# A change to a kernel

A Trainium2 kernel in raw Bass. Each change is traced through the code before it is run; then its result is given, and at the end why.

## The inputs

From the reference program:

~~~python
D_MODEL = 1024
BATCH = 1
SEQ = 512
DEPTH = 2
DEC_BATCH = 8
DEC_SEQ = 1
PAST_LEN = 4096
PAGE_SIZE = 128
MLA_HEADS = 8
Q_RANK = 384
KV_RANK = 256
NOPE_DIM = 64
ROPE_DIM = 32
V_DIM = 64
MLA_WIDTH = MLA_HEADS * V_DIM
ROPE_THETA = 10000.0
Q_BLOCK = 128
GMLP_GROUPS = 8
GMLP_CHUNK = 128
GMLP_WIDTH = 512
GMLP_GDIM = GMLP_WIDTH // GMLP_GROUPS
GLA_HEADS = 4
GLA_DK = 64
GLA_DV = 128
GLA_KW = GLA_HEADS * GLA_DK
GLA_VW = GLA_HEADS * GLA_DV
GLA_GATE_RANK = 16
GLA_TAU = 16.0
GLA_CHUNK = 64
N_BRANCH = 3
D_FF = ((8 * D_MODEL // 3 + 255) // 256) * 256
IN_SPLITS = (Q_RANK, KV_RANK, ROPE_DIM, GMLP_WIDTH, GMLP_WIDTH, GLA_KW, GLA_KW, GLA_VW,
             GLA_GATE_RANK, GLA_VW, N_BRANCH * D_MODEL)
D_IN = sum(IN_SPLITS)
kernel_name = 'hybrid_mla_gmlp_gla_decoder_step'
~~~

The reference program's inputs, by name, type and shape:

~~~text
x_prompt: float32 [1, 512, 1024]
x_sample: float32 [8, 1, 1024]
cache_ckv: float32 [2, 320, 128, 256]
cache_krope: float32 [2, 320, 128, 32]
state_gla: float32 [2, 8, 4, 64, 128]
page_table: int32 [8, 32]
g_mix: float32 [2, 1024]
w_in: float32 [2, 1024, 6320]
g_q: float32 [2, 384]
w_uq: float32 [2, 384, 8, 96]
g_kv: float32 [2, 256]
w_uk: float32 [2, 256, 8, 64]
w_uv: float32 [2, 256, 8, 64]
g_v: float32 [2, 512]
b_v: float32 [2, 512]
w_s: float32 [2, 8, 128, 128]
b_s: float32 [2, 8, 128]
w_a2: float32 [2, 16, 256]
b_a: float32 [2, 256]
g_gla: float32 [2, 128]
w_pa: float32 [2, 512, 1024]
w_pb: float32 [2, 512, 1024]
w_pc: float32 [2, 512, 1024]
w_o: float32 [2, 1024, 1024]
g_ffn: float32 [2, 1024]
w_gu: float32 [2, 1024, 5632]
w_down: float32 [2, 2816, 1024]
g_final: float32 [1024]
~~~

## The kernel

This version passes the check below. Parts that the changes do not touch are left out, as marked.

~~~python
import numpy as np
from contextlib import ExitStack
import concourse.bass as bass
from concourse import mybir
F32, F32R, BF16, I32 = mybir.dt.float32, mybir.dt.float32r, mybir.dt.bfloat16, mybir.dt.int32
ALU, ACT, AX = mybir.AluOpType, mybir.ActivationFunctionType, mybir.AxisListType
D, TP, TS, DEPTH, DEC = 1024, 512, 8, 2, 8
T, HT = TP + TS, (TP + TS) // 2
KD = D // 128
PAGE, NPG = 128, 32
H, QR, KVR, NOPE, ROPE = 8, 384, 256, 64, 32
GW, GH, GV = 512, 4, 128
DFF = 2816
KF = DFF // 128
C_Q, C_KV, C_KR, C_U, C_V = 0, 384, 640, 672, 1184
C_GQ, C_GK, C_GV, C_GA, C_GG, C_GATE = 1696, 1952, 2208, 2720, 2736, 3248
SC = float((NOPE + ROPE) ** -0.5)
NEG = -1e30
LEVELS = [16, 8, 4, 2, 1, 32, 64]
POFF = {3: 0, 0: 512, 2: 640, 1: 1024}
TOFF = {0: 0, 1: 512, 3: 896, 2: 1024}
G_MIX, G_Q, G_KV, G_V, B_V, B_A, G_GLA, G_FFN, G_FIN = 0, 8, 11, 13, 17, 21, 23, 24, 32
# ... lines 23 to 39 stand in the diff
    inv = np.power(np.float32(10000.0), -np.arange(16, dtype=np.float32) * np.float32(2.0) / np.float32(32.0)).astype(np.float32)
    ang = (pos[None, :] * inv[:, None]).astype(np.float32)
    cos, sin = np.cos(ang), np.sin(ang)
    cos2, sin2 = np.concatenate([cos, cos]), np.concatenate([-sin, sin])
    one = np.ones((64, T), np.float32)
    rot = np.concatenate([one, cos2, sin2, cos2, sin2, one, cos2, cos2, cos2, cos2, sin2, sin2, sin2, sin2])
    rot = rot.reshape(4, 128, T).transpose(1, 0, 2).reshape(128, 4 * T)
    i = np.arange(128)
    ident = np.eye(128)
# ... lines 49 to 77 left out
def host_slab(name, v, l):
# ... lines 79 to 103 left out
    if name == "ga":
# ... lines 105 to 126 left out
def laid_out(v):
# ... lines 128 to 140 left out
    uk = v["w_uk"].reshape(DEPTH, KVR, 4, 128).transpose(0, 2, 3, 1)
# ... lines 142 to 161 left out
    def mark(self, key, event=None, by=1):
        sem = self.sem(key)
        self.count[key] += by
        self.last = (key, self.count[key])
        if event is not None:
            layer = -1 if event.split()[0] in ("raw", "whi", "wlo") else self.layer
            assert (layer, event) not in self.at, event
            self.at[layer, event] = self.last
        return sem, by
    def same(self, event, other):
        self.at[self.layer, event] = self.at[self.layer, other]
    def upto(self, event, layer=None):
        if not self.known:
            return self.sem("pages_loaded"), 16
        layer = self.layer if layer is None else layer
        key, value = self.known[layer, event] if (layer, event) in self.known else self.known[-1, event]
        return self.sem(key), value
# ... lines 179 to 181 left out
def plan():
    groups, slabs, narrow = [], [], set()
    def lin(*names):
        for n in names:
            groups.append(n)
            slabs.append((n, n))
    lin("ckv0")
    groups.append("n1")
    lin("ckv1", "krA")
    groups.append("nkv")
    lin("krB", "cq0", "cq1", "cq2")
    groups.extend(["nq", "v01", "v23", "smpT"])
# ... lines 194 to 197 left out
    def scores(h):
        groups.extend([f"s{h}a", f"s{h}b"])
    lin("v0", "q0", "q1")
    key(0)
    lin("v1")
    scores(0)
    lin("q2", "v2")
    for h in range(8):
# ... lines 206 to 210 left out
        if h in PROMPT_FILLERS:
            lin(PROMPT_FILLERS[h])
        else:
            groups.extend({4: ["bm"], 5: ["ql"], 7: ["bv", "Sn"]}[h])
# ... lines 215 to 217 left out
        if h + 3 < 8:
            lin(f"q{h + 3}")
    groups.extend(["K0", "o7"])
    wide = len(groups)
    for n, name in enumerate(KEY_FILLERS):
        lin(name)
        groups.extend(f"K{w // 4}" for w in range(KEY_START[n], KEY_START[n + 1]) if w % 4 == 0)
        if n == 2:
            groups.extend(["vt01", "vt23"])
        if n == 4:
            groups.extend([f"mx{i}" for i in range(4)])
    groups.extend(["at", "as"])
    lin("g10")
    groups.extend(["pn", "pt0n", "O"])
    for c in range(8):
        if c < 7:
            groups.append(f"pt{c + 1}n")
# ... lines 235 to 240 stand in the diff
    lin("g01")
    between = (["oh", "Ks0"], ["P00", "Us0"], ["Ks1", "g02", "os0"], ["P01", "Us1"], ["g03", "os1"], ["P02"], ["g04"])
    for n, names in enumerate(between):
        groups.extend([f"L{2 * n}", f"L{2 * n + 1}"])
        for name in names:
            (lin if name[0] in "gP" else groups.append)(name)
    groups.extend(["Kt0", "Kt1"])
    lin("P03")
    groups.extend(["U0", "U1"])
    lin("g05")
    groups.append("oc0")
    lin("P04")
    groups.extend(["no00", "no01", "oc1"])
    lin("g06")
    groups.extend(["no10", "no11"])
    lin("P05", "g07", "P06", "P07", "g20", "g21")
    for m in range(8):
        lin(f"P2{m}")
        if m < 6:
            lin(f"g2{m + 2}")
    lin(*[f"wo{m}" for m in range(8)])
    for f in range(KF):
        lin(f"gt{f}")
        if f == 0:
            groups.append("n2")
        lin(f"up{f}")
    for m in range(8):
        groups.append(f"dn{m}")
        slabs.extend((f"dn{m}{i}", f"dn{m}") for i in range(3))
# ... lines 270 to 281 left out
def places(groups, narrow):
    at, before, held, turn = {}, {}, {}, 0
    first, used = {}, [-3, -3, -2, -2, -4, -4, -1, -1]
    for n, g in enumerate(groups):
# ... lines 286 to 289 left out
        elif g in ("pn", "O"):
# ... lines 291 to 295 left out
        elif g in ("mx1", "mx3"):
# ... lines 297 to 310 left out
        before[g] = sorted({held[b] for b in banks if b in held}, key=groups.index)
# ... lines 312 to 328 left out
def trunk(nc, a, known):
    groups, slabs, narrow = plan()
    first_bank, before, ahead = places(groups, narrow)
    si = {n: i for i, (n, _) in enumerate(slabs)}
    NS = len(slabs)
    stack = ExitStack()
    with stack:
        S = Signals(nc, stack, known)
        mark, upto, own = S.mark, S.upto, S.own
        cursor = [(nc.sbuf_base + 31) // 32 * 32]
        top = [0]
        def sb(name, shape, dt=F32):
            size = int(np.prod(shape[1:])) * mybir.dt.size(dt)
            t = nc.alloc_sbuf_tensor_at(name, shape, dt, offset=cursor[0])
            cursor[0] += (size + 31) // 32 * 32
            top[0] = max(top[0], cursor[0])
            return t
        x_at = cursor[0]
        xT = sb("xT", [128, KD, T])
        hh, hl = sb("hh", [128, KD, T], F32R), sb("hl", [128, KD, T], F32R)
        raw_at = cursor[0]
        raw = [sb(f"raw{i}", [128, 1024]) for i in range(RAW_RING)]
        cursor[0] = raw_at
# ... lines 352 to 357 left out
        var, rs0, rs = sb("var", [128, T]), sb("rs0", [128, T]), sb("rs", [128, T])
# ... lines 359 to 369 left out
        cursor[0] = x_at
        brh[1], brl[1] = sb("hbh", [128, 4, T], F32R), sb("hbl", [128, 4, T], F32R)
        cursor[0] = x_at
        brh[0], brl[0] = sb("hah", [128, 4, T], F32R), sb("hal", [128, 4, T], F32R)
        cursor[0] = fixed
        oa = sb("oa", [128, 4, TP])
        kx_most = sb("kx_most", [128, 7, KCOL])
        mix_at = fixed + 16640
        cursor[0] = mix_at
        macc = sb("macc", [128, KD, T])
        after_acc = cursor[0]
        cursor[0] = mix_at
# ... lines 382 to 388 left out
        cursor[0] = after_acc
# ... lines 390 to 415 left out
        cursor[0] = mix_at
        wukT = sb("wukT", [128, 4, 2, 128])
        cursor[0] = mix_at + 4160
        kx_last = sb("kx_last", [128, 1, KCOL])
        cursor[0] = mix_at + 6240
        vtok = sb("vtok", [128, 4, 512])
        assert cursor[0] <= after_acc
        cursor[0] = tail_at
        wsT = sb("wsT", [128, 8, 128])
        bsb, w00 = sb("bsb", [128, 4, 128]), sb("w00", [128, 4])
        cursor[0] = tail_at
# ... lines 427 to 429 left out
        cursor[0] = sample_at
        wuvf = sb("wuvf", [128, 2, 512])
        Oacc, OT = sb("Oacc", [128, KVR]), sb("OT", [128, 2, 128])
        assert cursor[0] <= queries_at
        cursor[0] = queries_at
        qlz = sb("qlz", [128, 6, DEC, 32])
        ring_at = cursor[0]
        kpg = [sb(f"kpg{i}", [128, 4, 2, KCOL]) for i in range(K_SLOTS)]
        after_ring = cursor[0]
        assert ring_at + 4 * 8 * KCOL <= after_queries and cursor[0] <= after_heads
        cursor[0] = ring_at
        vpg = [sb(f"vpg{i}", [128, 4, KVR]) for i in range(V_SLOTS)]
        pT = [sb("pT0", [128, 4, 128])]
        pTn = sb("pTn", [8, 128])
        assert cursor[0] <= after_ring
        cursor[0] = queries_at
# ... lines 446 to 451 stand in the diff
        pT.append(sb("pT1", [128, 4, 128]))
        ysm = sb("ysm", [128, 4, TS])
        sgs = [sb(f"sg{i}", [128, 2, T]) for i in range(2)]
        ga = sb("ga", [17, T])
        efs, ebl = sb("efs", [128, 2, TS]), sb("ebl", [128, 2, 4])
        mxs, lc = sb("mxs", [128, 9]), sb("lc", [128, 9])
        nms, rec = sb("nms", [128, 2]), sb("rec", [128, 4])
        wa2 = sb("wa2", [17, 256])
        zsm = sb("zsm", [128, 2, 2 * TS])
        assert cursor[0] <= tail_at, (cursor[0], tail_at)
        cursor[0] = fixed
# ... lines 463 to 465 left out
        assert cursor[0] <= mix_at
        cursor[0] = after_acc
        brh[2], brl[2] = sb("hch", [128, 4, T], F32R), sb("hcl", [128, 4, T], F32R)
        after_c = cursor[0]
        cursor[0] = sq_at
        ztok, stok = sb("ztok", [128, 4, 256]), sb("stok", [128, 4, 256])
        assert cursor[0] <= var_at
        cursor[0] = sq_at
        kvs = sb("kvs", [8, 3, 128])
        cursor[0] = var_at
        bts = [sb(f"bt{p}", [128, TP]) for p in range(2)]
        assert cursor[0] <= var_at + 4160
        cursor[0] = queries_at
        S0, S1 = sb("S0", [128, DEC, 128]), sb("S1", [128, DEC, 128])
        assert cursor[0] <= after_c
        cursor[0] = after_c
# ... lines 482 to 489 left out
        cursor[0] = after_ring
# ... lines 491 to 496 left out
        cursor[0] = ring_at + 4 * 1024 * V_SLOTS
        assert after_c + 5 * 4096 <= cursor[0]
        Salls = [sb("Sall0", [128, 5, 128])]
        cursor[0] = after_ring
        Salls.append(sb("Sall1", [128, 5, 128]))
        cursor[0] = mix_at
        mh = sb("mh", [128, KD, T], F32R)
        cursor[0] = after_c
        ml = sb("ml", [128, KD, T], F32R)
        cursor[0] = fixed
# ... lines 507 to 512 left out
        def pair(g, n=HT):
            s = first_bank[g]
            return PS[:, s:s + 2, 0:n]
        def halves(ap):
            return ap.rearrange("p (a b) -> p a b", a=2)
# ... lines 518 to 524 left out
        def wait_slab_used(eng, who, i):
# ... lines 526 to 528 left out
            eng.wait_ge(*upto(f"pe {last}" if is_last else f"read {name}", l))
# ... lines 530 to 554 left out
        def _(dve):
# ... lines 556 to 558 left out
            def weights(i):
                while split[0] <= min(max(S.layer, 0) * NS + i + AHEAD, DEPTH * NS - 1):
                    k = split[0]
                    n = slab_columns(slabs[k % NS][0])
                    s = k % RAW_RING
                    dve.wait_ge(*upto(f"whi {k}"))
                    dve.tensor_tensor(wl[s][:, 0:n], raw[s][:, 0:n], wh[k % W_RING][:, 0:n].bitcast(F32), ALU.subtract).then_inc(*mark("w_low_ready", f"wlo {k}"))
                    split[0] += 1
# ... lines 567 to 572 left out
            def rsqrt(c, width, eps, out):
                dve.wait_ge(*upto(f"pe {c}"))
                dve.wait_ge(*own())
                dve.tensor_scalar(halves(var[:, :]), pair(c), 1.0 / width, eps, ALU.mult, ALU.add).then_inc(*mark("var_ready", f"free {c}"))
# ... lines 577 to 603 left out
            def evac(g, dst, src, e=None):
                dve.wait_ge(*upto(f"pe {g}"))
                dve.tensor_copy(dst, src).then_inc(*mark("dve_evac", e or f"free {g}"))
# ... lines 607 to 619 left out
            for k in range(8):
                dve.wait_ge(*upto(f"x in {k}"))
                y = scaled_row(xT, k, G_MIX, "h", -1)
                if prev is not None:
                    lo(f"h{k - 1}", [(hl[:, k - 1, :], prev[:, :], hh[:, k - 1, :])])
# ... lines 625 to 627 left out
            lo("h7", [(hl[:, 7, :], prev[:, :], hh[:, 7, :])])
# ... lines 629 to 634 left out
            for l in range(DEPTH):
                S.enter(l)
                def low_rank(n, dst):
                    weights(si[n])
                    dve.wait_ge(*upto(f"pe {n}"))
                    dve.tensor_tensor(halves(dst), pair(n), halves(rs[:, :]), ALU.mult).then_inc(*mark("dve_evac", f"free {n}"))
                weights(si["ckv0"])
                rsqrt("n1", D, 1e-6, rs)
# ... lines 643 to 647 left out
                dve.tensor_tensor(halves(krt[:, :]), pair("krA"), halves(rotk[:, 0, :]), ALU.mult).then_inc(*mark("dve_evac", "free krA"))
                rsqrt("nkv", KVR, 1e-6, var)
# ... lines 650 to 652 left out
                dve.tensor_tensor(halves(krot[:, :]), pair("krB"), halves(rotk[:, 1, :]), ALU.mult).then_inc(*mark("dve_evac", "free krB"))
# ... lines 654 to 658 left out
                dve.tensor_tensor(krot[:, :], krot[:, :], rs[:, :], ALU.mult).then_inc(*mark("value_ready", "krot"))
# ... lines 660 to 665 left out
                for i, g in enumerate(("v01", "v23")):
                    lo(g, [(vl[:, 2 * i:2 * i + 2, :], pair(g, 512), vh[:, 2 * i:2 * i + 2, :])])
# ... lines 668 to 671 left out
                dve.tensor_copy(smp[0:8, 256:288], bank("smpT")[0:8, 256 + 64:256 + 96]).then_inc(*mark("dve_evac", "free smpT"))
                dve.tensor_copy(kn[:, 0:2, :], ckvf[:, :, TP:T])
                dve.tensor_copy(kn[:, 2, :], krot[:, TP:T]).then_inc(*mark("dve_evac", "kn"))
                normed(3, lambda k: cqf[:, k, :], G_Q, cqh, cql, "cqn")
                def queries(h):
# ... lines 677 to 680 left out
                    dve.tensor_tensor(halves(y[:, :]), pair(f"q{h}"), halves(rot[:, e, :]), ALU.mult).then_inc(*mark("value_ready", f"y q{h}"))
                    dve.wait_ge(*upto(f"y q{h}"))
                    dve.wait_ge(*own())
                    dve.tensor_copy(qsf[:, h, :], y[:, TP:T]).then_inc(*mark("dve_evac", f"qs {h}"))
# ... lines 685 to 713 left out
                def turned(h, half):
                    if half == "a":
                        lo(f"pt{h}a", [(PTl[:, 0:1024].rearrange("p (a b) -> p a b", a=2), pair(f"pt{h}a", 512),
# ... lines 717 to 719 left out
                def centred():
                    dve.wait_ge(*upto("pe bm"))
                    dve.wait_ge(*upto("v summed"))
                    for i in range(4):
                        ins = dve.scalar_tensor_tensor(halves(vf[:, i, :]), pair("bm"), -1.0 / GW, halves(vf[:, i, :]),
                                                       ALU.mult, ALU.add)
                        ins.then_inc(*mark("value_ready", f"vc {i}" if i < 3 else "free bm"))
                def latent_queries():
# ... lines 728 to 738 left out
                    ins.then_inc(*mark("dve_evac", "free ql"))
# ... lines 740 to 748 left out
                for h in range(8):
# ... lines 750 to 763 left out
                    elif h == 7:
                        dve.wait_ge(*upto("pe Sn"))
                        dve.tensor_tensor(sn8[:, :], bank("Sn")[:, 0:8], newm[:, 0:8], ALU.add).then_inc(*mark("dve_evac", "free Sn"))
# ... lines 767 to 779 left out
                def key_maximum(n):
                    dve.wait_ge(*upto(f"free K{n}"))
                    dve.tensor_reduce(mxs[:, n:n + 1], scs[:, 512 * n:512 * n + 512], AX.X, ALU.max).then_inc(*mark("dve_evac", f"max K{n}"))
                def spatial():
                    dve.wait_ge(*upto("u scaled"))
                    pend = []
                    for i in range(4):
# ... lines 787 to 791 left out
                        dve.tensor_tensor(y[:, 0:TP].rearrange("p (c t) -> p c t", c=4),
                                          bank(f"mx{i}").rearrange("p (c t) -> p c t", c=4),
                                          bsb[:, i, :].unsqueeze(1).broadcast_to([128, 4, 128]), ALU.add).then_inc(*mark("dve_evac", f"free mx{i}"))
# ... lines 795 to 801 left out
                for n, name in enumerate(KEY_FILLERS):
# ... lines 803 to 807 left out
                    if name == "ga":
                        dve.memset(ga[:, :], 1.0).then_inc(*mark("dve_step"))
                        dve.wait_ge(*own())
                        dve.wait_ge(*upto("pe ga"))
                        dve.tensor_tensor(halves(ga[0:16, :]), pair("ga")[0:16], halves(rs[0:16, :]), ALU.mult).then_inc(*mark("dve_evac", "free ga"))
                    elif name[:2] == "gq":
                        dve.wait_ge(*upto("ha kept"))
                        dve.wait_ge(*upto(f"pe {name}"))
                        dve.scalar_tensor_tensor(halves(gqs[int(name[2])][:, :]), pair(name), 0.125, halves(rs[:, :]), ALU.mult, ALU.mult).then_inc(*mark("dve_evac", f"free {name}"))
                    else:
                        p, e = int(name[2]), int(name[-1])
                        if name == "gv00":
                            dve.wait_ge(*upto("read K11"))
                        dst = {"gk": gks[p][:, :], "gv": gvs[p][:, e, :], "gg": sgs[p][:, e, :]}[name[:2]]
                        dve.wait_ge(*upto(f"pe {name}"))
                        dve.tensor_tensor(halves(dst), pair(name), halves(rs[:, :]), ALU.mult).then_inc(*mark("dve_evac", f"free {name}"))
                    if n == 3:
                        dve.wait_ge(*upto("act uf"))
                        for i in range(4):
                            ins = dve.tensor_tensor(uf[:, i, :], uf[:, i, :], rs[:, :], ALU.mult)
                        ins.then_inc(*mark("dve_step", "u scaled"))
                    if n == 2:
                        dve.wait_ge(*upto("out ckv"))
                        dve.wait_ge(*upto("out kr"))
                        for k, g in enumerate(("vt01", "vt23")):
                            evac(g, vtok[:, 2 * k:2 * k + 2, :], pair(g, 512))
# ... lines 834 to 839 left out
                def gate(j, m):
# ... lines 841 to 844 left out
                    dve.tensor_tensor(halves(gsig[m % 2][:, :]), pair(f"g{j}{m}"), halves(rs[:, :]), ALU.mult).then_inc(*mark("gate_scaled", f"gate {j}{m}"))
                def merged(j, m):
                    dve.wait_ge(*upto(f"sig {j}{m}"))
                    dve.wait_ge(*upto(f"pe P{j}{m}"))
                    if j == 1:
                        dve.tensor_tensor(halves(macc[:, m, :]), pair(f"P1{m}"), halves(gsig[m % 2][:, :]), ALU.mult).then_inc(*mark("dve_evac", f"free P1{m}"))
                        return
                    dve.wait_ge(*own())
                    dve.tensor_tensor(halves(gtmp[:, :]), pair(f"P{j}{m}"), halves(gsig[m % 2][:, :]), ALU.mult).then_inc(*mark("dve_evac", f"free P{j}{m}"))
# ... lines 854 to 857 left out
                dve.tensor_scalar(ztok[:, :, :].rearrange("p (a c) d -> p a (c d)", a=2), pair("at", 512), 0.0, None, ALU.min).then_inc(*mark("value_ready", "zmin"))
# ... lines 859 to 892 left out
                for c in range(8):
                    if c:
                        gate(1, c)
                    if c < 7:
                        if c:
                            dve.wait_ge(*upto(f"read V{8 * c - 1}"))
# ... lines 899 to 910 left out
                        for i in range(3):
                            difference(i)
                    if c == 6:
                        dve.wait_ge(*upto("pe pt6n"))
                        for i in range(2):
                            decayed(i)
                            difference(i + 3)
                    if c == 7:
                        for i in (2, 3):
# ... lines 920 to 925 stand in the diff
                dve.tensor_reduce(rec[:, 0:1], lc[:, :], AX.X, ALU.add).then_inc(*mark("dve_step"))
                dve.wait_ge(*own())
                dve.reciprocal(rec[:, 1:2], rec[:, 0:1]).then_inc(*mark("dve_step"))
                dve.wait_ge(*own())
                dve.tensor_scalar(rec[:, 2:4], newm[:, 8:10], rec[:, 1:2], None, ALU.mult).then_inc(*mark("dve_step"))
                dve.wait_ge(*own())
                dve.wait_ge(*upto("pe O"))
                dve.tensor_scalar(Oacc[:, :], bank("O")[:, 0:256], rec[:, 2:3], None, ALU.mult).then_inc(*mark("dve_step"))
                dve.wait_ge(*own())
                dve.scalar_tensor_tensor(Oacc[:, :], bank("O")[:, 256:512], rec[:, 3:4], Oacc[:, :], ALU.mult, ALU.add).then_inc(*mark("dve_evac", "free O"))
                def sample_output():
# ... lines 937 to 941 left out
                    ins.then_inc(*mark("dve_evac", "free oh"))
                    lo("ysm", [(brl[0][:, :, TP:T], ysm[:, :, :], brh[0][:, :, TP:T])])
                def sample_state(p):
# ... lines 945 to 953 left out
                    ins.then_inc(*mark("dve_evac", f"free Us{p}"))
# ... lines 955 to 960 left out
                def near(i):
# ... lines 962 to 964 left out
                    dve.copy_predicated(ATd[p][:, :, :, :], lev[:, n, :].bitcast(I32).unsqueeze(1).unsqueeze(1).broadcast_to([128, 2, 4, 32]),
                                        pair(f"L{i}", 128).rearrange("p a (c t) -> p a c t", c=4)).then_inc(*mark("dve_evac", f"free L{i}"))
# ... lines 967 to 970 left out
                for p in range(2):
                    dve.wait_ge(*upto(f"pe D{p}"))
                    dve.tensor_tensor(ATd[p][:, :, :, :], pair(f"D{p}", 128).rearrange("p a (c t) -> p a c t", c=4),
                                      lev[:, 5, :].unsqueeze(1).unsqueeze(1).broadcast_to([128, 2, 4, 32]), ALU.mult).then_inc(*mark("dve_evac", f"free D{p}"))
# ... lines 975 to 1013 left out
                for p in range(2):
# ... lines 1015 to 1024 left out
                    ins.then_inc(*mark("dve_evac", f"free U{p}"))
                def head_variances(p):
                    for e in range(2):
                        dve.wait_ge(*upto(f"pe no{p}{e}"))
                        dve.tensor_scalar(halves(hv[e][:, :]), pair(f"no{p}{e}"), 1.0 / GV, 1e-6, ALU.mult, ALU.add).then_inc(*mark("var_ready", f"free no{p}{e}"))
# ... lines 1030 to 1039 left out
                def head_output(p, e):
# ... lines 1041 to 1047 left out
                    dve.tensor_tensor(y[:, :], y[:, :], sgs[p][:, e, :], ALU.mult).then_inc(*mark("value_ready", f"y hc{p}{e}"))
# ... lines 1049 to 1091 left out
                def gather(c, m):
                    if 2 <= m < 8:
                        dve.wait_ge(*upto(f"square {c}{m - 1}"))
                        dve.wait_ge(*own())
                        dve.tensor_tensor(rs[:, :], rs[:, :], sq[(m - 1) % 2][:, :], ALU.add).then_inc(*mark("squares_added", f"added {c}{m - 1}"))
                prev = None
                for m in range(8):
# ... lines 1099 to 1101 left out
                    dve.tensor_tensor(halves(xT[:, m, :]), pair(f"wo{m}"), halves(xT[:, m, :]), ALU.add).then_inc(*mark("dve_evac", f"free wo{m}"))
                    y = scaled_row(xT, m, G_FFN, "f", l)
                    if prev is not None:
                        lo(f"f{m - 1}", [(hl[:, m - 1, :], prev[:, :], hh[:, m - 1, :])])
                    prev = y
                lo("f7", [(hl[:, 7, :], prev[:, :], hh[:, 7, :])])
                prev = None
                for f in range(KF):
                    weights(si[f"gt{f}"])
                    if f == 0:
                        rsqrt("n2", D, 1e-6, rs)
# ... lines 1113 to 1116 left out
                    dve.tensor_tensor(halves(fsig[f % 2][:, :]), pair(f"gt{f}"), halves(rs[:, :]), ALU.mult).then_inc(*mark("gate_scaled", f"scaled {f}"))
# ... lines 1118 to 1121 left out
                    dve.tensor_tensor(fsig[f % 2][:, :], fsig[f % 2][:, :], rs[:, :], ALU.mult).then_inc(*mark("dve_step"))
                    dve.wait_ge(*own())
                    dve.wait_ge(*upto(f"pe up{f}"))
                    dve.tensor_tensor(halves(y[:, :]), pair(f"up{f}"), halves(fsig[f % 2][:, :]), ALU.mult).then_inc(*mark("value_ready", f"y ff{f}"))
# ... lines 1126 to 1128 left out
                for m in range(8):
# ... lines 1130 to 1133 left out
                    dve.tensor_tensor(halves(xT[:, m, :]), pair(f"dn{m}"), halves(xT[:, m, :]), ALU.add).then_inc(*mark("dve_evac", f"free dn{m}"))
                    if l + 1 < DEPTH:
# ... lines 1136 to 1138 left out
                        if prev is not None:
                            lo(f"h{m - 1}", [(hl[:, m - 1, :], prev[:, :], hh[:, m - 1, :])])
                        prev = y
                if prev is not None:
                    lo("h7", [(hl[:, 7, :], prev[:, :], hh[:, 7, :])])
            dve.wait_ge(*upto("pe nx"))
            dve.wait_ge(*own())
            dve.tensor_scalar(halves(var[:, :]), PS[:, 6:8, 0:HT], 1.0 / D, 1e-6, ALU.mult, ALU.add).then_inc(*mark("end_var"))
            dve.wait_ge(S.sem("end_rs0"), 1)
            dve.tensor_tensor(rs[:, :], rs0[:, :], rs0[:, :], ALU.mult).then_inc(S.sem("end_step"), 1)
            dve.wait_ge(S.sem("end_step"), 1)
            dve.scalar_tensor_tensor(rs[:, :], rs[:, :], -0.5, var[:, :], ALU.mult, ALU.mult).then_inc(S.sem("end_step"), 1)
            dve.wait_ge(S.sem("end_step"), 2)
            dve.scalar_tensor_tensor(rs[:, :], rs[:, :], 1.5, rs0[:, :], ALU.add, ALU.mult).then_inc(S.sem("end_step"), 1)
            dve.wait_ge(S.sem("end_step"), 3)
            for k in range(8):
                dve.scalar_tensor_tensor(xT[:, k, :], xT[:, k, :], gn[:, G_FIN + k:G_FIN + k + 1], rs[:, :],
                                         ALU.mult, ALU.mult).then_inc(S.sem("end_y"), 1)
        @block.scalar
        def _(act):
# ... lines 1159 to 1165 left out
            def weights(i):
                while split[0] <= min(max(S.layer, 0) * NS + i + AHEAD, DEPTH * NS - 1):
                    k = split[0]
                    act.wait_ge(*upto(f"raw {k}"))
                    if k >= W_RING:
                        wait_slab_used(act, "act", k - W_RING)
                    n = slab_columns(slabs[k % NS][0])
                    act.activation(wh[k % W_RING][:, 0:n], raw[k % RAW_RING][:, 0:n], ACT.Copy).then_inc(*mark("w_high_ready", f"whi {k}"))
                    split[0] += 1
                    load(k + RAW_RING - W_RING)
            nsq = [0]
            def square(src, halved=False):
# ... lines 1178 to 1180 left out
                act.activation(halves(sq[i % 2][:, :]) if halved else sq[i % 2][:, :], src, ACT.Square).then_inc(*mark("square_ready", f"sq {i}"))
# ... lines 1182 to 1201 left out
            for k in range(8):
# ... lines 1203 to 1207 left out
                hi(f"h{k}", [(hh[:, k, :], y[:, :])], [f"y h{k}"])
# ... lines 1209 to 1211 left out
            for l in range(DEPTH):
# ... lines 1213 to 1233 left out
                for i, g in enumerate(("v01", "v23")):
                    hi(g, [(vh[:, 2 * i:2 * i + 2, :], pair(g, 512))], [f"pe {g}"])
# ... lines 1236 to 1256 left out
                def turned(h, half):
                    if half == "a":
                        hi(f"pt{h}a", [(PTh[:, 0:1024].rearrange("p (a b) -> p a b", a=2), pair(f"pt{h}a", 512))],
# ... lines 1260 to 1266 left out
                def branch_b(name):
# ... lines 1268 to 1270 left out
                    act.activation(halves(dst), pair(name), ACT.Copy).then_inc(*mark("act_evac", f"free {name}"))
# ... lines 1272 to 1311 left out
                def branch_c(name):
                    if name[:2] == "gg":
                        act.wait_ge(*upto(f"free {name}"))
                        dst = sgs[int(name[2])][:, int(name[3]), :]
                        act.activation(dst, dst, ACT.Silu).then_inc(*mark("act_step", f"silu {name}"))
                for n, name in enumerate(KEY_FILLERS):
# ... lines 1318 to 1325 left out
                    branch_c(name)
# ... lines 1327 to 1334 left out
                act.activation(stok[:, :, :].rearrange("p (a c) d -> p a (c d)", a=2), pair("at", 512), ACT.Abs).then_inc(*mark("act_evac", "free at"))
# ... lines 1336 to 1346 left out
                        act.activation(dds[i % 3][:, :], dds[i % 3][:, :], ACT.Exp).then_inc(*mark("act_evac", f"E {i}"))
                    else:
                        act.wait_ge(*upto(f"z {i - 3}"))
                        act.activation(dds[i % 3][:, :], bts[p][:, :], ACT.Exp).then_inc(*mark("act_evac", f"E {i}"))
                for c in range(8):
                    weights(si[f"P1{c}"])
                    if c == 2:
                        act.wait_ge(*upto("pe bb"))
# ... lines 1355 to 1360 stand in the diff
                        for i in range(3):
                            decays(i)
                    if c == 6:
                        for i in (3, 4):
                            decays(i)
                    if c == 7:
                        act.activation(efs[:, :, :], zsm[:, 0, :].rearrange("p (a b) -> p a b", a=2), ACT.Exp, scale=1.0 / 16.0)
                        for p in range(2):
# ... lines 1369 to 1371 left out
                def far(i):
# ... lines 1373 to 1375 left out
                    src = pair(f"L{i}", 512).rearrange("p a (c t) -> p a c t", c=4)
# ... lines 1377 to 1419 left out
                for p in range(2):
                    act.wait_ge(*upto(f"pe Vt{p}"))
                    act.activation(Vts[p][:, :, :, :].rearrange("p (a c) v w -> p a (c v w)", a=2), pair(f"Vt{p}", 512), ACT.Copy).then_inc(*mark("act_evac", f"free Vt{p}"))
# ... lines 1423 to 1480 left out
                def row_square(c, m):
# ... lines 1482 to 1485 left out
                    act.activation(sq[m % 2][:, :] if m else rs[:, :], xT[:, m, :], ACT.Square).then_inc(*mark("square_ready", f"square {c}{m}"))
                for m in range(9):
                    if m < 8:
                        weights(si[f"wo{m}"])
                    if m:
# ... lines 1491 to 1493 left out
                        hi(f"f{m - 1}", [(hh[:, m - 1, :], y[:, :])], [f"y f{m - 1}"])
# ... lines 1495 to 1508 left out
                for m in range(9):
# ... lines 1510 to 1512 left out
                    if m:
                        act.wait_ge(*upto(f"free dn{m - 1}"))
                        row_square("nx", m - 1)
                        if l + 1 < DEPTH:
                            y = ynext()
                            hi(f"h{m - 1}", [(hh[:, m - 1, :], y[:, :])], [f"y h{m - 1}"])
# ... lines 1519 to 1521 left out
        def _(pe):
# ... lines 1523 to 1537 left out
            def linear(g, parts, xh, xl, c0=0, full=T, ready=None):
                begin(g)
                total = sum(nk_of(n) for n in parts)
                k0 = 0
                for n in parts:
                    pe.wait_ge(*upto(f"wlo {S.layer * NS + si[n]}"))
                    for k in range(nk_of(n)):
                        if ready:
                            pe.wait_ge(*upto(f"{ready}{k0}", S.layer - (ready == "lo h")))
                        w = [slab(n, True)[:, k, c0:c0 + 128], slab(n, False)[:, k, c0:c0 + 128]]
                        if full == T:
                            for b in range(2):
                                c = slice(HT * b, HT * b + HT)
                                ins = passes(bank(g, b)[:, 0:HT], w, [xh[:, k0, c], xl[:, k0, c]], k0, k0 == 0, k0 == total - 1)
                        else:
                            ins = passes(bank(g)[:, 0:full], w, [xh[:, k0, 0:full], xl[:, k0, 0:full]], k0, k0 == 0, k0 == total - 1)
                        k0 += 1
                    if n != parts[-1]:
                        ins.then_inc(*mark("slab_read", f"read {n}"))
                ins.then_inc(*mark("group_ready", f"pe {g}"))
# ... lines 1558 to 1576 left out
            def row_sum(c, place, of, layer):
                for tile, e, stop in ((rs, f"added {of}6", False), (sq[1], f"square {of}7", True)):
# ... lines 1579 to 1588 left out
            for l in range(DEPTH):
# ... lines 1590 to 1592 left out
                linear("ckv0", ["ckv0"], hh, hl, ready="lo h")
# ... lines 1594 to 1598 left out
                linear("ckv1", ["ckv1"], hh, hl)
                linear("krA", ["krA"], hh, hl)
# ... lines 1601 to 1603 left out
                linear("krB", ["krB"], hh, hl)
                linear("cq0", ["cq0"], hh, hl)
                linear("cq1", ["cq1"], hh, hl)
                linear("cq2", ["cq2"], hh, hl)
# ... lines 1608 to 1628 left out
                def query(h):
                    linear(f"q{h}", [f"q{h}"], cqh, cql, ready=None if h else "lo cqn")
                def key(j):
                    linear(f"k{j}", [f"uk{j}"], ckvh, ckvl, 0, TP)
# ... lines 1633 to 1699 left out
                def branch_b(name):
                    linear(name, [name], hh, hl)
# ... lines 1702 to 1736 left out
                def keys(w):
# ... lines 1738 to 1753 left out
                    if w % 4 < 3:
                        ins.then_inc(*mark("keys_read", f"read K{w}"))
                    else:
                        ins.then_inc(*mark("group_ready", f"pe K{n}"))
                        S.same(f"read K{w}", f"pe K{n}")
# ... lines 1759 to 1764 left out
                def values(col):
                    c = col // 4
                    pe.wait_ge(*upto(f"free pt{c}n"))
                    for g in range(2):
                        u = 2 * col + g
                        pe.wait_ge(*upto(f"values {u}"))
                        for bj in range(4):
                            r = slice(32 * bj, 32 * bj + 32)
                            ins = pe.matmul(bank("O")[r, 256 * g:256 * g + 256], pT[c % 2][:, col % 4, r],
                                            vpg[VALUE_SLOT[u]][:, bj, :], start=False, stop=u == 63)
                        if u < 63:
                            ins.then_inc(*mark("values_read", f"read V{u}"))
                    if col == 31:
                        ins.then_inc(*mark("group_ready", "pe O"))
# ... lines 1779 to 1803 left out
                for n, name in enumerate(KEY_FILLERS):
                    begin(name)
                    pe.wait_ge(*upto(f"wlo {l * NS + si[name]}"))
                    for k in range(8):
                        for b in range(2):
                            c = slice(HT * b, HT * b + HT)
                            ins = passes(bank(name, b)[:, 0:HT], [slab(name, True)[:, k, :], slab(name, False)[:, k, :]],
                                         [hh[:, k, c], hl[:, k, c]], k, k == 0, k == 7)
                        if k == 7:
                            ins.then_inc(*mark("group_ready", f"pe {name}"))
                        if k in KEY_STEPS[n]:
                            keys(KEY_START[n] + KEY_STEPS[n].index(k))
# ... lines 1816 to 1820 left out
                pe.wait_ge(*upto("free ga"))
                pe.wait_ge(*upto("ld wa2"))
                for c in range(4):
                    ins = pe.matmul(bank("at", c // 2)[:, 256 * (c % 2):256 * (c % 2) + 256], ga[:, 128 * c:128 * c + 128], wa2[:, :], start=True, stop=True)
                ins.then_inc(*mark("group_ready", "pe at"))
                begin("as")
                for p in range(2):
                    ins = pe.matmul(bank("as")[:, 8 * p:8 * p + 8], wa2[:, 128 * p:128 * p + 128], ga[:, TP:T], start=True, stop=True)
# ... lines 1829 to 1831 left out
                for k in range(8):
# ... lines 1833 to 1837 left out
                    for b in range(2):
                        c = slice(HT * b, HT * b + HT)
                        ins = passes(bank("g10", b)[:, 0:HT], [slab("g10", True)[:, k, :], slab("g10", False)[:, k, :]],
                                     [hh[:, k, c], hl[:, k, c]], k, k == 0, k == 7)
                ins.then_inc(*mark("group_ready", "pe g10"))
                begin("O")
                pe.wait_ge(*upto("free pn"))
                for bj in range(4):
                    r = slice(32 * bj, 32 * bj + 32)
                    pe.matmul(bank("O")[r, :].rearrange("p (g r) -> p g r", g=2), pTn[:, r],
                              smp[:, 0:256].unsqueeze(1).broadcast_to([8, 2, 256]), start=True, stop=False)
                for c in range(8):
# ... lines 1850 to 1852 left out
                    values(4 * c + 1)
                    if c == 2:
                        begin("bb")
                        pe.wait_ge(*upto("lf"))
                        for p in range(2):
                            for n in range(4):
                                ins = pe.matmul(bank("bb", p)[:, 128 * n:128 * n + 128], ztok[:, n, 128 * p:128 * p + 128], tri[:, :], start=True, stop=True)
                        ins.then_inc(*mark("group_ready", "pe bb"))
# ... lines 1861 to 1866 stand in the diff
                    else:
                        linear("g00", ["g00"], hh, hl)
                        values(4 * c + 3)
                def gate(j, m):
                    linear(f"g{j}{m}", [f"g{j}{m}"], hh, hl)
                def branch(j, m):
                    pe.wait_ge(*upto("lo ysm" if j == 0 else "lo hc11"))
                    linear(f"P{j}{m}", [f"P{j}{m}"], brh[j], brl[j])
# ... lines 1875 to 1950 left out
                pe.wait_ge(*upto("free O"))
# ... lines 1952 to 2013 left out
                for m in range(8):
                    linear(f"wo{m}", [f"wo{m}"], mh, ml, ready=None if m else "lo mix")
                for f in range(KF):
                    linear(f"gt{f}", [f"gt{f}"], hh, hl, ready=None if f else "lo f")
# ... lines 2018 to 2020 left out
                    linear(f"up{f}", [f"up{f}"], hh, hl)
                for m in range(8):
                    linear(f"dn{m}", [f"dn{m}{i}" for i in range(3)], fh, fl, ready=None if m else "lo ff")
# ... lines 2024 to 2027 left out
        def _(sp):
# ... lines 2029 to 2041 left out
            for l in range(DEPTH):
# ... lines 2043 to 2074 left out
                for i in range(16):
# ... lines 2076 to 2085 left out
                    if KEY_HOLDER[w] is not None:
                        sp.wait_ge(*upto(f"read K{KEY_HOLDER[w]}"))
# ... lines 2088 to 2095 left out
                for i in range(16):
                    numbers = page_numbers(mybir.EngineType.SP, 2 * i)
                    for q in range(2):
                        u = 4 * i + 2 * q
                        sp.wait_ge(*upto(SLOT_LEFT[VALUE_SLOT[u]] if VALUE_HOLDER[u] is None else f"read V{VALUE_HOLDER[u]}"))
                        for bj in range(4):
                            sp.dma_start(vpg[VALUE_SLOT[u]][:, bj, :],
                                         a["cache_vals"][bass.ds(l, 1), bass.ds(numbers[4 * q + bj], 1), :, :].rearrange("a n p r -> p (a n r)")).then_inc(
                                *mark(f"values_loaded{VALUE_SLOT[u]}", f"values {u}" if bj == 3 else None, 16))
                sp.dma_start(wuvf[:, :, :], a["w_uv"][bass.ds(l, 1), :, :].rearrange("a (k p) m -> p (a k) m", p=128)).then_inc(*mark("wuvf_loaded", "ld wuvf", 16))
                sp.wait_ge(*upto("pe P17"))
                sp.dma_start(brl[0][:, :, 0:TP].bitcast(F32), a["ha_keep"]).then_inc(*mark("ha_back", "ha back", 16))
                sp.wait_ge(*upto("read V61"))
                sp.dma_start(S0[:, :, :], a["state_gla"][bass.ds(l, 1), :, 0:2, :, :].rearrange("a b h k v -> (a h k) b v")).then_inc(*mark("s0_loaded", "S0 0", 16))
                for p in range(2):
                    sp.wait_ge(*upto(f"free Us{p}"))
                    sp.dma_start(a["new_gla_sample"][bass.ds(l, 1), :, 2 * p:2 * p + 2, :, :].rearrange("a b h k v -> (a h k) b v"), S1[:, :, :]).then_inc(*mark("gla_s_stored", f"out S1 {p}", 16))
                    if p == 0:
                        sp.dma_start(S0[:, :, :], a["state_gla"][bass.ds(l, 1), :, 2:4, :, :].rearrange("a b h k v -> (a h k) b v")).then_inc(*mark("s0_loaded", "S0 1", 16))
                for p in range(2):
                    sp.wait_ge(*upto(f"free U{p}"))
                    sp.dma_start(a["new_gla_prompt"][bass.ds(l, 1), 0, 2 * p:2 * p + 2, :, :].rearrange("a h k v -> (a h k) v"), Salls[p][:, 4, :]).then_inc(*mark("gla_stored", f"out Sall {p}", 16))
                sp.wait_ge(*upto("pe P07"))
                sp.dma_start(xT[:, :, :], a["x_keep"]).then_inc(*mark("x_back", "x back", 16))
# ... lines 2120 to 2128 left out
        def _(pool):
            S.enter(-1)
            pool.wait_ge(*upto("pages clamped"))
            for l in range(DEPTH):
# ... lines 2133 to 2136 left out
                for k in range(4):
                    pool.wait_ge(*upto(f"free v{k}"))
                    pool.tensor_tensor(vf[:, k, :], vf[:, k, :], rs[:, :], ALU.mult).then_inc(*mark("pool_step"))
# ... lines 2140 to 2148 left out
                for w in [3, 1] + list(range(5, 32, 2)):
# ... lines 2150 to 2152 left out
                    if KEY_HOLDER[w] is not None:
                        pool.wait_ge(*upto(f"read K{KEY_HOLDER[w]}"))
# ... lines 2155 to 2159 left out
                for i in range(16):
                    numbers = page_numbers(mybir.EngineType.Pool, 2 * i + 1)
                    for q in range(2):
                        u = 4 * i + 2 * q + 1
                        pool.wait_ge(*upto(SLOT_LEFT[VALUE_SLOT[u]] if VALUE_HOLDER[u] is None else f"read V{VALUE_HOLDER[u]}"))
                        for bj in range(4):
                            pool.dma_start(vpg[VALUE_SLOT[u]][:, bj, :],
                                           a["cache_vals"][bass.ds(l, 1), bass.ds(numbers[4 * q + bj], 1), :, :].rearrange("a n p r -> p (a n r)")).then_inc(
                                *mark(f"values_too_loaded{VALUE_SLOT[u]}", f"values {u}" if bj == 3 else None, 16))
# ... lines 2169 to 2177 left out
_OUTS = [("y_t", (128, KD, T)), ("new_ckv_prompt", (DEPTH, 128, 2, TP)), ("new_krope_prompt", (DEPTH, ROPE, TP)),
         ("new_gla_prompt", (DEPTH, 1, GH, 64, GV)), ("new_ckv_sample", (DEPTH, DEC, 1, KVR)),
         ("new_krope_sample", (DEPTH, DEC, 1, ROPE)), ("new_gla_sample", (DEPTH, DEC, GH, 64, GV)),
         ("new_gmlp_v_sample", (DEPTH, 128, 4, DEC))]
def kernel(**inputs):
# ... lines 2183 to 2204 left out
    ckv = o["new_ckv_prompt"].transpose(0, 3, 2, 1).reshape(DEPTH, 1, TP, KVR)
# ... lines 2206 to 2209 left out
~~~

## The check

Each version is built for the chip and then run in the instruction-level simulator with its race detector on. The run must end, and the outputs must be finite and agree with the reference within bounds. A version can fail by a data race, a semaphore race, a deadlock, NaN or inf, wrong values, a read of memory that it has not written, or a refusal by the build. The simulator fills memory that was never written with NaN and refuses most reads of bytes that still belong to an earlier tile. The race detector takes semaphore waits and drains, with what follows from them, as order. Queue order serves between TensorE's matmuls and transposes, except in the row-tile case below; on another engine it does not order a compute instruction's write after an earlier compute instruction's read, whatever the distance. It also counts as data races, when nothing orders them, two engines on one PSUM bank and 32-partition quadrant, reads included; two matmuls from different row tiles of one tiling mode into one bank and quadrant; and two Pool instructions in which different Q7 cores both read or both write the same 16 partitions, the cores being counted from each operand's start partition. A wait on an engine's compute instruction covers its earlier compute instructions. Most reads of SBUF or PSUM bytes last written under another tensor's name are refused, padding included.

## Change 1, to the kernel above

~~~diff
--- before.py
+++ after.py
@@ -23,17 +23,17 @@
 RAW_RING, W_RING, AHEAD = 5, 3, 2
 K_SLOTS, V_SLOTS = 3, 6
 KCOL = 2 * PAGE + PAGE * ROPE // 128
-KEY_FILLERS = ("ga", "gg00", "gg01", "gq0", "gk0", "gv00", "gv01", "gq1", "gk1", "gv10", "gv11", "gg10", "gg11")
+KEY_FILLERS = ("ga", "gg00", "gg01", "gq0", "gk0", "gv00", "gv01", "gq1", "gk1", "gv10", "gv11", "gg10")
 KEYS_FIRST = 2
-KEY_STEPS = [(2, 5, 7) if n % 3 == 1 else (3, 7) for n in range(len(KEY_FILLERS))]
+KEY_STEPS = [(2, 5, 7) if n % 2 == 1 else (3, 7) for n in range(len(KEY_FILLERS))]
 KEY_START = [KEYS_FIRST + sum(len(s) for s in KEY_STEPS[:n]) for n in range(len(KEY_FILLERS) + 1)]
 KEYS_DONE = {next(n for n in range(len(KEY_FILLERS)) if KEY_START[n + 1] >= 4 * k + 4): k for k in range(8)}
 KEY_SLOT = [w % 4 if w < 12 else (w - 12) % K_SLOTS for w in range(32)]
 KEY_HOLDER = [max((v for v in range(w) if KEY_SLOT[v] == KEY_SLOT[w]), default=None) for w in range(32)]
 FIRST_SLOTS, LATER_SLOTS = (7, 8, 5, 0, 1, 2, 3, 4, 6), (5, 0, 1, 2, 3, 4, 6)
-VALUE_SLOT = [FIRST_SLOTS[u % 9] if u < 27 else LATER_SLOTS[(u - 27) % 7] for u in range(64)]
+VALUE_SLOT = [9, 10] + [FIRST_SLOTS[(u - 2) % 9] if u < 29 else LATER_SLOTS[(u - 29) % 7] for u in range(2, 64)]
 VALUE_HOLDER = [max((v for v in range(u) if VALUE_SLOT[v] == VALUE_SLOT[u]), default=None) for u in range(64)]
-SLOT_LEFT = {7: "pe mx3", 8: "pe mx3", 5: "read K29", 0: "read K30", 1: "read K30", 2: "read K31", 3: "read K31", 4: "read K31", 6: "read K31"}
+SLOT_LEFT = {9: "pe mx3", 10: "pe mx3", 7: "pe mx3", 8: "pe mx3", 5: "read K29", 0: "read K30", 1: "read K30", 2: "read K31", 3: "read K31", 4: "read K31", 6: "read K31"}
 PROMPT_FILLERS = {0: "v3", 1: "u0", 2: "u1", 3: "u2", 6: "u3"}
 def constants():
     pos = np.concatenate([np.arange(TP), np.full(TS, NPG * PAGE)]).astype(np.float32)
@@ -235,6 +235,8 @@
         if c == 2:
             groups.append("bb")
         lin(f"P1{c}")
+        if c == 3:
+            lin("gg11")
         lin(f"g1{c + 1}" if c < 7 else "g00")
     narrow.update(groups[wide:])
     groups.extend(["Vt0", "Vt1", "D0", "D1", "Ot"])
@@ -446,6 +448,8 @@
         vpg.append(sb("vpg6", [128, 4, KVR]))
         cursor[0] = mix_at + 4 * 2080
         vpg.extend(sb(f"vpg{i}", [128, 4, KVR]) for i in (7, 8))
+        cursor[0] = mix_at
+        vpg.extend(sb(f"vpg{i}", [128, 4, KVR]) for i in (9, 10))
         assert cursor[0] <= after_acc
         cursor[0] = after_ring
         scs = sb("scs", [128, NPG * PAGE])
@@ -920,6 +924,10 @@
                             decayed(i)
                             difference(i + 3)
                     merged(1, c)
+                    if c == 3:
+                        weights(si["gg11"])
+                        dve.wait_ge(*upto("pe gg11"))
+                        dve.tensor_tensor(halves(sgs[1][:, 1, :]), pair("gg11"), halves(rs[:, :]), ALU.mult).then_inc(*mark("dve_evac", "free gg11"))
                     weights(si[f"g1{c + 1}" if c < 7 else "g00"])
                 gate(0, 0)
                 dve.wait_ge(*upto("exps 7"))
@@ -1355,6 +1363,9 @@
                         for p in range(2):
                             ins = act.activation(bts[p][:, :], bank("bb", p), ACT.Copy, scale=1.0 / 16.0)
                         ins.then_inc(*mark("act_evac", "free bb"))
+                    if c == 3:
+                        weights(si["gg11"])
+                        branch_c("gg11")
                     if c < 7:
                         gate(1, c + 1)
                     if c == 5:
@@ -1861,6 +1872,8 @@
                     pe.wait_ge(*upto("lo hb3"))
                     linear(f"P1{c}", [f"P1{c}"], brh[1], brl[1])
                     values(4 * c + 2)
+                    if c == 3:
+                        linear("gg11", ["gg11"], hh, hl)
                     if c < 7:
                         values(4 * c + 3)
                         linear(f"g1{c + 1}", [f"g1{c + 1}"], hh, hl)
~~~

### Trace

1. The diff, hunk by hunk.
   - Constants: `KEY_FILLERS` loses "gg11" (13 to 12). `KEY_STEPS` uses `n % 2`, so `KEY_START` and `KEYS_DONE` move. `VALUE_SLOT` puts u=0,1 in new slots 9,10 and shifts the cycles by two. `SLOT_LEFT` gains 9 and 10. `VALUE_HOLDER` follows.
   - `plan`: "gg11" becomes a linear group and slab after P13, ahead of g14.
   - Allocation: vpg9 and vpg10 go at `mix_at`.
   - DVE, c == 3: weights, wait, and evacuation of gg11 into `sgs[1][:, 1, :]`.
   - ACT, c == 3: weights and Silu of gg11.
   - PE, c == 3: `linear("gg11", ...)` after `values(14)`.

2. Key count. The even n give 2 steps and the odd n give 3, so 6*2 + 6*3 = 30. `KEY_START` is 2,4,7,9,12,14,17,19,22,24,27,29,32, and all 32 waves are covered. `KEYS_DONE` maps n = 0,2,3,5,7,8,10,11 to k = 0..7, with distinct keys. The K groups start at w=4 (n=1), 8 (n=2), 12 (n=4), 16 (n=5), 20 (n=7), 24 (n=9), 28 (n=10). The PE loop issues the same waves at the same n. The plan comes out consistent.

3. Does `dve.wait_ge(*upto("read K11"))` at gv00 still name an earlier event? Wave 11 runs in n=3 (9,10,11) and gv00 is n=5. PE reaches wave 11 first, so no cycle arises there. The vtok evacuation at n=2 and the mx groups at n=4 keep their places.

4. vpg9 and vpg10 in bytes. One slot is 4*256*4 = 4096. vpg9 is mix_at+0..4096 and vpg10 is +4096..8192. vpg7 starts at 4*2080 = 8320. The assert now sees mix_at+8192, below `after_acc` = mix_at+16640; vpg8 ends at +16512, so both pairs fit.

5. Who holds those bytes first? wukT covers +0..4096, kx_last +4160..5312 and vtok from +6240. wukT is a PE operand of the head phase. kx_last serves key slot 3, last read by wave 11 at n=3. vtok is read by the mx matmuls after n=4. "pe mx3" is a later PE completion, which covers the earlier PE reads. The older tensors of lines 382 to 388 are not printed, so nothing is decided on them.

6. Who takes those bytes next? `macc[:, 0]` is written by `merged(1, 0)` after `pe P10`. Slots 9 and 10 serve u=0 and u=1, both in `values(0)`. PE runs the columns in order, `values(4 * c + 1)` stands before P1c, and the Trainium skill on TensorE says matmuls complete in program order. The macc row 0..3 writes are therefore behind V0 and V1. Closed by the wait on `pe P10`.

7. Slots 7 and 8 at macc rows 4..7. Slot 7 has u=2,11,20 and slot 8 has u=3,12,21. u=21 is column 10, in c=2. `merged(1, 4)` waits for P14, later on PE. This also closes.

8. The cycle switch at u=29. Slots for u=2..28 are `FIRST_SLOTS[(u-2)%9]`: u=4 is slot 5, u=5 is slot 0, u=10 is slot 6, u=22 slot 5, u=28 slot 6. Then u=29 is slot 5 (holder 22), u=30 slot 0 (holder 23), u=36 slot 5 (holder 29). Each load waits for its holder's read. Parity puts even u on SP and odd u on Pool, with `values_loaded{slot}` and `values_too_loaded{slot}` separate, and two loads of one slot are separated by a read. No problem in the ring itself.

9. The end of the cycle. Slot 6 is taken when (u-29)%7 = 6, so u = 35, 42, 49, 56, 63. In the passing code the test was (u-27)%7 = 6, so 33, 40, 47, 54, 61. The last user of slot 6 moves from u=61 to u=63.

10. Does anything rely on 61? SP has `sp.wait_ge(*upto("read V61"))` followed by `sp.dma_start(S0[:, :, :], ...)`. The allocation has `cursor[0] = queries_at`, `vpg.append(sb("vpg6", [128, 4, KVR]))`, and later `cursor[0] = queries_at`, `S0, S1 = sb("S0", [128, DEC, 128]), ...`. S0 is 8*128*4 = 4096 bytes at `queries_at`; vpg6 is 4096 bytes at `queries_at`. They are the same bytes. That wait was exactly the last read of vpg6, and the diff leaves it unchanged.

11. Could another wait on SP cover V63? Ahead of the S0 load, SP waits for "pe P17". On PE at c=7 the order is values(29), P17, values(30), then `linear("g00", ...)`, then values(31). P17 is older than V61. `read V61` is marked in values(30). u=62 and 63 belong to values(31), after all of g00. The SP loads themselves end at u=62, whose holder is u=55. Nothing SP waits on reaches u=63.

12. What overlaps? Pool loads u=63 into vpg6 after `read V56`, with completion on `values_too_loaded6`, which PE waits for in values(31). SP's S0 load writes the same 4096 bytes per partition after V61. The two DMA writes have no wait between them. The Trainium skill's page on DMA names the completion semaphore as the ordering for two such DMAs, both writes and on different queues. PE's matmuls of u=63 read `vpg[6]` at column 31, also unordered with the S0 write. With g00 standing between V61 and V63, the S0 load has ample time to land first, so real data would be lost as well.

13. gg11, in brief. Plan, PE, DVE and ACT all place it after P13 and ahead of g14. ACT's `branch_c` waits for "free gg11", DVE's `merged(1, 3)` needs sig 13 from ACT's gate at c=2, and DVE waits for "pe gg11". No cycle shows. `sgs[1][:, 1, :]` is a vector write in SBUF with one PSUM input. Bank assignment is in lines left out.

14. Weighing. The new slots and gg11 hold in the printed lines. The stale literal "read V61" leaves S0's load unordered against the u=63 load and its PE read, on every schedule and in both layers. The S0 write against Pool's write to vpg6 is met before PE's read, so a data race is the forecast; a refused read of bytes under another name is the runner-up.

Verdict before the run: it fails with a data race (chance of passing: 4 in 100).

### Result

The version failed with a data race.

~~~text
RaceCondition: Single-core race (core 0)
WRITE(S0_182) without proper synchronization with prior op WRITE(vpg6_150) that updates values_too_loaded6 to 208, but this WRITE only waited on values_too_loaded6 >= 192. Both are SDMA packets (numbered per (queue, engine) ring, over the whole run, in the order their producers registered them): prior is packets on SWDGE queue 0 (qPoolDynamic) engines 0,1,2,3,4,5,6,7,8,9,10,11,12,13,14,15 (#252 on engine 0); current is packets on HWDGE queue of SP (qSPDynamicHW) engines 0,1,2,3,4,5,6,7,8,9,10,11,12,13,14,15 (#289 on engine 0): different DMA queues, and nothing but a waited semaphore orders pac [cut]
Prior Instruction I-31901 :  PL DMACopy out=[dt.float32@vpg6_150_set:[[1024, 128], [1, 256]], R64[Pool_bcreg0_lo:Pool_bcreg0_hi]] in=[dt.float32@in_cache_vals_set:R[Pool_tmp_31899][[256, 128], [1, 256]], R64[Pool_bcreg0_lo:Pool_bcreg0_hi]] queue=qPoolDynamic mode=Copy oob_is_err=True cce_op=AluOpType.bypass single_packet=False ant_dge_precooked=False  update:S[values_too_loaded6]+=16
Current Instruction I-27553 :  SP DMACopy wait:S[values_read]>=62 out=[dt.float32@S0_182_set:[[1024, 128], [128, 8], [1, 128]]] in=[dt.float32@in_state_gla_set:[[128, 128], [32768, 8], [1, 128]]] queue=qSPDynamicHW mode=Copy oob_is_err=True cce_op=AluOpType.bypass single_packet=False ant_dge_precooked=True  update:S[s0_loaded]+=16
~~~

## Trying a fix

Steps 9 to 12 found it: in the message `S0_182` on SP (`values_read` >= 62, that is V61) meets Pool's write of `vpg6_150`. 208 is the first DMA of u=63, 192 the last of u=49. V63 is marked only as "pe O", so S0 must wait for that event.

~~~diff
--- before.py
+++ after.py
@@ -2119,5 +2119,5 @@
                 sp.wait_ge(*upto("pe P17"))
                 sp.dma_start(brl[0][:, :, 0:TP].bitcast(F32), a["ha_keep"]).then_inc(*mark("ha_back", "ha back", 16))
-                sp.wait_ge(*upto("read V61"))
+                sp.wait_ge(*upto("pe O"))
                 sp.dma_start(S0[:, :, :], a["state_gla"][bass.ds(l, 1), :, 0:2, :, :].rearrange("a b h k v -> (a h k) b v")).then_inc(*mark("s0_loaded", "S0 0", 16))
                 for p in range(2):
~~~

PE reads u=63 only after its four loads and then marks "pe O", so the wait orders S0 after both the write and the reads of `vpg6`. Everything PE needs up to there, u=62 included, is issued earlier on SP, so no cycle shows. The risk is a second stale wait in the left-out lines: slots 1 to 4 also have later last users, and tensors at `after_c` likely share their bytes. Chance of passing: 82 in 100.

The patched version passed the check.

The pass confirms that "pe O" orders the S0 load behind Pool's last load of slot 6 and PE's read of it, and that no second fault shows in the simulator; the patched version was not run on a chip. This cures the fault. It gives up the S0 load's overlap with `g00` and `values(31)`. "Everything PE needs up to there" is too wide: Pool, not SP, issues the odd u. The warning about `after_c` guessed at left-out lines.

## Why change 1 failed

The deciding rule is stated by the Trainium skill's page on DMA: a wait on the first DMA's completion semaphore orders the writes of two DMAs, and the same engine or queue does not. Before the change, u=61 was slot 6's last user, so `read V61` stood behind every load and read of `vpg6`. A chip is exposed too: either load may land last, leaving S0 or the value page overwritten. How often that happens was not run.

The trace in hindsight. The forecast was right, by the real cause. Steps 9 to 12 decided it.

Step 8 has a false phrase: "Each load waits for its holder's read". The first user of each slot, u = 0 to 10, has no holder and waits on `SLOT_LEFT`.

Step 12's "real data would be lost as well" guesses at timing; the code shows only that it can be. Steps 5 and 13 rest partly on left-out lines; the pass bears them out in the simulator only.

To carry over. When a change re-deals ring slots, recompute the last user of every slot and compare it with each hard-coded wait, such as `read V61`, that guards a buffer placed over that slot.
